# A change to a kernel

A Trainium2 kernel in raw Bass. Each change is traced through the code before it is run; then its result is given, and at the end why.

## The inputs

From the reference program:

~~~python
D_MODEL = 1024
BATCH = 1
SEQ = 512
DEPTH = 2
DEC_BATCH = 8
DEC_SEQ = 8
PAST_LEN = 4096
PAGE_SIZE = 128
N_MIXERS = 2
N_MLSTM = (DEPTH + 1) // 2
N_S5 = DEPTH // 2
M_HEADS = 8
QK_DIM = D_MODEL // 2
V_DIM = D_MODEL
DK = QK_DIM // M_HEADS
DV = V_DIM // M_HEADS
MLSTM_CHUNK = 64
IN_COLS = 2 * QK_DIM + 2 * V_DIM + 2 * M_HEADS
S5_GROUP = 16
S5_GROUPS = D_MODEL // S5_GROUP
S5_STATE = 64
DT_MIN = 0.001
DT_MAX = 0.1
D_FF = 4 * D_MODEL
EPS = 1e-6
kernel_name = "mlstm_s5_hybrid_decode_step"
~~~

The reference program's inputs, by name, type and shape:

~~~text
x_prompt: float32 [1, 512, 1024]
x_sample: float32 [8, 8, 1024]
state_mlstm_C: float32 [1, 8, 8, 64, 128]
state_mlstm_n: float32 [1, 8, 8, 64]
state_mlstm_m: float32 [1, 8, 8]
state_s5_re: float32 [1, 8, 64, 64]
state_s5_im: float32 [1, 8, 64, 64]
norm_mix_g: float32 [2, 1024]
norm_ffn_g: float32 [2, 1024]
norm_final_g: float32 [1024]
mlstm_w_in: float32 [1, 1024, 3088]
mlstm_b_i: float32 [1, 8]
mlstm_b_f: float32 [1, 8]
mlstm_head_norm_g: float32 [1, 1024]
mlstm_w_out: float32 [1, 1024, 1024]
s5_lambda_re: float32 [1, 64, 64]
s5_lambda_im: float32 [1, 64, 64]
s5_log_dt: float32 [1, 64]
s5_b_re: float32 [1, 64, 64, 16]
s5_b_im: float32 [1, 64, 64, 16]
s5_c_re: float32 [1, 64, 16, 64]
s5_c_im: float32 [1, 64, 16, 64]
s5_d: float32 [1, 1024]
s5_w_glu: float32 [1, 1024, 2048]
ffn_w_up: float32 [2, 1024, 4096]
ffn_w_down: float32 [2, 4096, 1024]
~~~

## The kernel

This version passes the check below. Parts that the changes do not touch are left out, as marked.

~~~python
from contextlib import ExitStack
import numpy as np
import concourse.bass as bass
from concourse import mybir
ALU = mybir.AluOpType
ACT = mybir.ActivationFunctionType
F32 = mybir.dt.float32
F32R = mybir.dt.float32r
P = 128
D = 1024
KT = D // P
B = 8
T = 8
TS = B * T
L = 512
N = TS + L
HN = N // 2
COLS = N // T
# ... lines 19 to 24 left out
FF = 4
G = 64
GC = 16
SP = 64
GP = G // 2
# ... lines 30 to 37 left out
I_FFN = (33, 113)
I_GLU = 97
HID0 = (8, 48)
N_SLABS = 177
V_MIX0, V_MIX1, V_FFN0, V_FFN1, V_FIN, V_HEAD, V_SKIP = range(7)
def build(nc, x_prompt, x_sample, st_C, st_n, st_m, st_re, st_im, g_mix, g_ffn, g_fin, w_in, b_i, b_f,
          g_head, w_out, lam_re, lam_im, log_dt, b_re, b_im, c_re, c_im, s5_d, w_glu, w_up, w_down,
          y_prompt, y_sample, p_C, p_n, p_m, p_re, p_im, s_C, s_n, s_m, s_re, s_im):
# ... lines 46 to 51 stand in the diff
    slab_up = [w_up[l].rearrange("(k p) c -> p k c", p=P) for l in range(2)]
    slab_down = [w_down[l].rearrange("(f k p) c -> p f k c", p=P, k=KT) for l in range(2)]
    ctx = ExitStack()
    with ctx:
        def sb(name, shape, dt=F32, stack=None):
            return (stack or ctx).enter_context(nc.sbuf_tensor(name, shape, dt))
# ... lines 58 to 62 left out
        acc = sb("acc", [P, N])
        sqb = sb("sqb", [P, N])
        ident = sb("ident", [P, P])
# ... lines 66 to 69 left out
        cT = sb("cT", [P, 2, GP, GC])
# ... lines 71 to 74 left out
        gs = sb("gs", [8, 32])
# ... lines 76 to 81 left out
        with ExitStack() as late_taps:
            late = sb("late", [P, 2, KT, N], stack=late_taps)
# ... lines 84 to 111 left out
        with ExitStack() as s5_mem:
            EC = sb("EC", [P, GP, SP], stack=s5_mem)
            ES = sb("ES", [P, GP, SP], stack=s5_mem)
            bb = sb("bb", [P, 2, GP, GC], stack=s5_mem)
            PW = sb("PW", [P, 3, T + 1, GP], stack=s5_mem)
            CA = sb("CA", [P, 2, GP, T + 1, GC], stack=s5_mem)
            CT = CA[:].rearrange("p r g j c -> p (r g j c)")
            srow = sb("srow", [P, 4, P], stack=s5_mem)
            prow = sb("prow", [2 * GP, P], stack=s5_mem)
            h0 = sb("h0", [P, 2, B, GP], stack=s5_mem)
            with ExitStack() as ffn_mem:
                rbuf = sb("rbuf", [P, N], stack=ffn_mem)
                tbuf = sb("tbuf", [P, N], stack=ffn_mem)
                qbuf = sb("qbuf", [P, N], stack=ffn_mem)
                braw = sb("braw", [P, 2, GP, GC], stack=ffn_mem)
                braw_row = braw[:, 1].rearrange("p g c -> p (g c)")
                dsel = braw_row[:, 96:112]
                dterm = braw[:, 0, 0:KT, :]
# ... lines 130 to 137 stand in the diff
                hP = sb("hP", [P, 2, GP], stack=s5_run)
                R2 = sb("R2", [P, COLS], stack=s5_run)
            with ExitStack() as glu_mem:
                gbuf = sb("gbuf", [P, N], stack=glu_mem)
                sbuf = sb("sbuf", [P, N], stack=glu_mem)
# ... lines 143 to 151 left out
        with ExitStack() as s5_a:
            U2 = sb("U2", [P, G, COLS], stack=s5_a)
            with ExitStack() as un_mem:
                unat = sb("unat", [P, KT, N], stack=un_mem)
            GT = sb("GT", [P, 2, 8, P], stack=s5_a)
            MT = sb("MT", [P, 2, 8, P], stack=s5_a)
            hN = sb("hN", [P, 2, B, GP], stack=s5_a)
# ... lines 159 to 165 stand in the diff
        with ExitStack() as fin_mem:
            xf = sb("xf", [P, KT, N], stack=fin_mem)
            ybuf = sb("ybuf", [P, NB, D], stack=fin_mem)
        finished = [ys] + [ybuf[:, i] for i in range(NB)]
        ps = ctx.enter_context(nc.psum_tensor("ps", [P, 8, 512], F32))
# ... lines 171 to 178 left out
        def sems(names):
            return [ctx.enter_context(nc.semaphore(n)) for n in names.split()]
        (x_in, vec_in, lam_in, craw_in, nrow_in, gate_in, b_in, st5_in) = sems(
            "x_in vec_in lam_in craw_in nrow_in gate_in b_in st5_in")
        (dve_step, act_step, pool_step) = sems(
            "dve_step act_step pool_step")
        (const_done, xt_done, x_ready, vec_pe, vec_ready, lam_pe, lam_act, lam_dve, craw_pe, craw_ready) = sems(
            "const_done xt_done x_ready vec_pe vec_ready lam_pe lam_act lam_dve craw_pe craw_ready")
        (whi_done, w_ready, slab_done) = sems(
            "whi_done w_ready slab_done")
        (sq_done, sq0_done, sq7_done, acc_done, xhi_done, xg_ready, stat_done, rms_done, R_ready) = sems(
            "sq_done sq0_done sq7_done acc_done xhi_done xg_ready stat_done rms_done R_ready")
        (scaled, squared, hhi_done, hid_ready) = sems(
            "scaled squared hhi_done hid_ready")
        (gate_pe, gate_act, am_ready, q4_clear, q4_ready, m_ready, dec_rhs, tk_pe, ex_ready) = sems(
            "gate_pe gate_act am_ready q4_clear q4_ready m_ready dec_rhs tk_pe ex_ready")
        (att_const, kv_done, kv_act, kv_dve, osig_act, osig_ready, us_done, us_arg, us_exp, es_ready) = sems(
            "att_const kv_done kv_act kv_dve osig_act osig_ready us_done us_arg us_exp es_ready")
        (u_done, s_done, exp_done, p_done, p_masked) = sems(
            "u_done s_done exp_done p_done p_masked")
        (qblk_ready, ncol_ready, pv_done, ot_act, ot_ready, ssq_done, ms_ready, rstd_ready, htok_ready,
         ht_done, hf_ready) = sems(
            "qblk_ready ncol_ready pv_done ot_act ot_ready ssq_done ms_ready rstd_ready htok_ready ht_done "
            "hf_ready")
        (kws_ready, upa_done, upb_done, cb_done, c_new, n_pe, n_rows) = sems(
            "kws_ready upa_done upb_done cb_done c_new n_pe n_rows")
        (bb_done, pool_pre, taps_done, kt_act, taps_set, taps_out, h0_act) = sems(
# ... lines 206 to 220 stand in the diff
            def link(self, ins):
                self.n += 1
                ins.then_inc(self.own, 1)
                self.eng.wait_ge(self.own, self.n)
        def load_slab(sp, base, j, src):
# ... lines 226 to 228 left out
            sp.dma_start(raw[:, s], src).then_inc(raw_in[s], 16)
        def split_hi(act, base, j):
# ... lines 231 to 233 left out
            act.wait_ge(raw_in[s], 16 * (base // 2 + 1) + 16 * j)
            nc.scalar.activation(whi[:, s], raw[:, s], ACT.Copy).then_inc(whi_done, 1)
        def split_lo(dve, base, j):
            s = base % 2
            dve.wait_ge(whi_done, base + 1 + 2 * j)
            nc.vector.tensor_tensor(wlo[:, s], raw[:, s], whi[:, s].bitcast(F32),
                                    ALU.subtract).then_inc(w_ready, 1)
        def product(pe, base, j, rhs, ready=None, ks=range(KT)):
            s = base % 2
            hi, lo = rhs
            if 0 in ks:
                pe.wait_ge(w_ready, base + 1 + 2 * j)
                if base >= 2:
                    pe.wait_ge(ps_free[s], base // 2 + j)
            for k in ks:
                if ready:
                    pe.wait_ge(ready[0], ready[1] + k + 1)
                for n, (w, a) in enumerate(((whi, hi), (whi, lo), (wlo, hi))):
                    for c in range(2):
                        last = nc.tensor.matmul(ps[:, 2 * s + c, 0:HN], w[:, s, k, :],
                                                a[:, k, c * HN:(c + 1) * HN],
                                                start=(k == 0 and n == 0), stop=(k == KT - 1 and n == 2))
            if KT - 1 in ks:
                last.then_inc(slab_done, 1)
# ... lines 258 to 276 left out
        def wait_x(eng, stage, q, j=0):
            if stage == 0:
                eng.wait_ge(x_ready, q + 1)
            else:
                base, step = X_SLABS[stage]
                base += step * q
                eng.wait_ge(ps_free[base % 2], base // 2 + 1 + step * j)
# ... lines 284 to 288 left out
        def prep_lo(dve, k, n, v):
            dve.wait_ge(xhi_done, KT * n + 1 + k)
            nc.vector.scalar_tensor_tensor(tile(xg_lo, k), tile(x, k), gain(v, k), tile(xg_hi, k).bitcast(F32),
                                           ALU.mult, ALU.subtract).then_inc(xg_ready, 1)
        sq0 = (sqb[:], qkvo[:, 23])
        ACC0 = (0, 8, 16, 23, 31, 38)
        def square_sums(pool, stage):
            n0 = ACC0[stage]
            if stage:
                wait_x(pool, stage, 0)
                nc.gpsimd.tensor_tensor(acc[:], x[:, 0], x[:, 0], ALU.mult).then_inc(acc_done, 1)
            for k in range(1, ACC0[stage + 1] - n0):
                pool.wait_ge(acc_done, n0 + k)
                if stage:
                    wait_x(pool, stage, k)
                    nc.gpsimd.tensor_tensor(sqb[:], x[:, k], x[:, k], ALU.mult).then_inc(sq_done, 1)
                    pool.wait_ge(sq_done, n0 - KT - (stage - 1) + k)
                    sq = sqb[:]
                else:
                    pool.wait_ge(sq0_done, k)
                    sq = sq0[k % 2]
                nc.gpsimd.tensor_tensor(acc[:], acc[:], sq, ALU.add).then_inc(acc_done, 1)
# ... lines 311 to 317 stand in the diff
        OFF = [0, 512, 1024, 896]
        block = ctx.enter_context(nc.Block())
        @block.sync
        def _(sp):
# ... lines 322 to 330 left out
            with nc.allow_non_contiguous_dma(reason="80 numbers"):
                sp.dma_start(gs[:, M0:M0 + B], st_m[0].rearrange("b h -> h b")).then_inc(gate_in, 16)
                sp.dma_start(gs[:, BI:BI + 1], b_i.rearrange("a h -> h a")).then_inc(gate_in, 16)
                sp.dma_start(gs[:, BF:BF + 1], b_f.rearrange("a h -> h a")).then_inc(gate_in, 16)
# ... lines 335 to 347 left out
            def load_state(h):
# ... lines 349 to 351 left out
                else:
                    sp.wait_ge(c_out[s], 16 * 3 * (h // 2))
                for b2 in range(2):
                    sp.dma_start(Cst[b2 * DK:(b2 + 1) * DK, s, :, 0:DV],
                                 st_C[0, b2::2, h].rearrange("b d e -> d b e")).then_inc(c_in[s], 16)
# ... lines 357 to 359 left out
            with nc.allow_non_contiguous_dma(reason="72 numbers"):
                sp.dma_start(s_m[0].rearrange("b h -> h b"), gs[:, MPT:MPT + B]).then_inc(out_done, 16)
                sp.dma_start(p_m[0].rearrange("b h -> h b"), gs[:, MPT + B:MPT + B + 1]).then_inc(out_done, 16)
            for h in range(H):
                s = h % 2
                sp.wait_ge(c_new, h + 1)
                for b2 in range(2):
                    sp.dma_start(s_C[0, b2::2, h].rearrange("b d e -> d b e"),
                                 Cst[b2 * DK:(b2 + 1) * DK, s, :, 0:DV]).then_inc(c_out[s], 16)
                sp.dma_start(p_C[0, 0, h], CP[:, s, :]).then_inc(c_out[s], 16)
# ... lines 370 to 378 left out
            def ffn_loads(l):
                up, down = I_FFN[l], I_FFN[l] + 8
# ... lines 381 to 395 left out
                with sp.Fori(0, 4) as j:
                    for q in range(2):
                        load_slab(sp, down + 48 + q, j, slab_down[l][:, FF - 1, :, bass.ds(q * P + j * (2 * P), P)])
            sp.wait_ge(out_done, 16 * 11)
            for s in range(2):
                sp.wait_ge(c_out[s], 16 * 3 * 4)
            for ri, a in enumerate((b_re, b_im)):
                for g2 in range(2):
                    sp.dma_start(braw[g2 * SP:(g2 + 1) * SP, ri],
                                 a[0].rearrange("(a b) p c -> b p a c", b=2)[g2]).then_inc(b_in, 16)
            for hf in range(2):
                for ri, a in enumerate((st_re, st_im)):
                    sp.dma_start(srow[:, 2 * ri + hf, :],
                                 a[0].rearrange("b (a g) p -> (b a) (g p)", g=2)[hf * P:(hf + 1) * P]).then_inc(st5_in, 16)
            ffn_loads(0)
            def load_u(half):
                sp.wait_ge(u_out, 16 * 4 * (half + 1))
                g = slice(half * G // 2, (half + 1) * G // 2)
# ... lines 414 to 427 stand in the diff
                    sp.wait_ge(taps_set, 1)
                    sp.dma_start(d_taps.rearrange("(k p) c -> p k c", p=P), ktap[:]).then_inc(taps_out, 16)
            load_u(1)
            def load_taps(k):
                s = k % 2
                if 2 <= k < KT - 2:
                    sp.wait_ge(sy_done, k - 1)
                for i in range(T):
                    sp.dma_start(taps_of[k][i * GC:(i + 1) * GC],
                                 d_taps[k * P:(k + 1) * P, i * GC:i * GC + P].rearrange("(g c) m -> c g m", c=GC)).then_inc(mt_in[s] if k < KT - 2 else late_in[s], 16)
# ... lines 438 to 443 stand in the diff
            def fetch_y(n):
                sp.wait_ge(y2_out[n % 2], 16 * T * (n // 2 + 1))
                for k in groups[n]:
                    if k >= 2:
                        sp.wait_ge(gel_done, k - 1)
                    if k == 1:
                        sp.wait_ge(r2_pe, 1)
                    sp.dma_start(yn[k % 2], d_y[k * P:(k + 1) * P].rearrange("p t b -> p (t b)")).then_inc(yn_in[k % 2], 16)
            for n, group in enumerate(groups):
# ... lines 453 to 458 stand in the diff
                    sp.dma_start(d_y[first * P:(last + 1) * P].rearrange("(g c) t b -> t c g b", c=GC)[i],
                                 U2[i * GC:(i + 1) * GC, 8 * first:8 * last + 8, :]).then_inc(y2_out[n % 2], 16)
                fetch_y(n)
            for i in range(2):
                load_slab(sp, I_GLU + 2 + i, 0, slab_glu[:, :, P + D * (1 - i):2 * P + D * (1 - i)])
            sp.wait_ge(ssend_rows, 1)
            for hf in range(2):
                for ri, a in enumerate((s_re, s_im)):
                    sp.dma_start(a[0].rearrange("b (a g) p -> (b a) (g p)", g=2)[hf * P:(hf + 1) * P],
                                 srow[:, 2 * ri + hf, :]).then_inc(out_done, 16)
            for ri, a in enumerate((p_re, p_im)):
                sp.dma_start(a[0, 0].rearrange("(a g) p -> a (g p)", g=2), prow[ri * GP:(ri + 1) * GP, :]).then_inc(out_done, 16)
# ... lines 471 to 481 left out
            sp.wait_ge(c_out[0], 16 * 3 * 4)
            sp.wait_ge(c_out[1], 16 * 3 * 4)
        @block.gpsimd
        def _(pool):
# ... lines 486 to 517 left out
            for h in range(H):
                nc.gpsimd.tensor_scalar(qkvo[:, 16 + h], qkvo[:, 16 + h], 1.0, 0.5, ALU.add, ALU.mult).then_inc(osig_ready, 1)
# ... lines 520 to 527 left out
            def n_column(h):
                pool.wait_ge(c_in[h % 2], 32 * (h // 2 + 1))
# ... lines 530 to 532 left out
            nc.gpsimd.tensor_tensor(es, es, Msk[:].unsqueeze(1).to_broadcast([TS, H, TS]), ALU.mult).then_inc(es_ready, 1)
# ... lines 534 to 545 left out
            def keys(h):
# ... lines 547 to 554 left out
                nc.gpsimd.tensor_tensor(Kblk[:, s], Kws[0:TS, s, 0, :].unsqueeze(1).to_broadcast([TS, B, DK]),
                                        MB[:].unsqueeze(2).to_broadcast([TS, B, DK]), ALU.mult).then_inc(kws_ready, 1)
# ... lines 557 to 583 left out
            for s in range(2):
                pool.wait_ge(c_out[s], 16 * 3 * 4)
            pool.wait_ge(hid_ready, 8)
# ... lines 587 to 590 left out
            while n < SP:
                step = [t[:, :, n - 1:n].to_broadcast([P, GP, n]) for t in (EC, ES)]
                tmp = [CT[:, i * GP * 32:i * GP * 32 + GP * n].rearrange("p (g c) -> p g c", c=n) for i in range(2)]
# ... lines 594 to 599 left out
            for m in (1, 2, 4):
                step = [PW[:, i, m:m + 1, :].to_broadcast([P, m, GP]) for i in range(2)]
                tmp = [ptmp[:, i, 0:m * GP].rearrange("p (m g) -> p m g", m=m) for i in range(2)]
# ... lines 603 to 606 left out
            tmp = [ptmp[:, i, 0:GP * GC].rearrange("p (g c) -> p g c", g=GP) for i in range(2)]
# ... lines 608 to 610 left out
            own.link(nc.gpsimd.tensor_tensor(dsel, braw_row[:, 64:80], braw_row[:, 80:96], ALU.add))
            own.link(nc.gpsimd.tensor_tensor(dterm, dsel.unsqueeze(1).to_broadcast([P, KT, GC]),
                                             vec[:, V_SKIP, :].unsqueeze(2).to_broadcast([P, KT, GC]), ALU.mult))
            for k in range(KT):
                g = slice(4 * k, 4 * k + 4)
                c = [cT[:, ri, g, :].unsqueeze(2).to_broadcast([P, 4, T + 1, GC]) for ri in range(2)]
                a = [PW[:, v, :, g].rearrange("p j g -> p g j").unsqueeze(3).to_broadcast([P, 4, T + 1, GC]) for v in range(3)]
                tmp = [ptmp[:, i].rearrange("p (g j c) -> p g j c", g=4, c=GC) for i in range(2)]
                t = nc.gpsimd.tensor_tensor
                t(tmp[0], c[0], a[0], ALU.mult)
                own.link(t(tmp[1], c[1], a[1], ALU.mult))
                own.link(t(CA[:, 0, g], tmp[0], tmp[1], ALU.subtract))
# ... lines 623 to 628 stand in the diff
            for g2 in range(2):
                hf = slice(g2 * SP, (g2 + 1) * SP)
# ... lines 631 to 672 stand in the diff
                last = nc.gpsimd.tensor_tensor(hN[:, ri], hN[:, ri], tmp[2 + ri], ALU.add)
                if not ri:
                    own.link(last)
            last.then_inc(pool_pre, 1)
            pool.wait_ge(pool_pre, 1)
# ... lines 678 to 680 left out
        def _(act):
# ... lines 682 to 699 left out
            for k in range(KT):
                prep_hi(act, k, 0, 0, 0, V_MIX0)
                if k == 0:
                    nc.scalar.activation(acc[:], x[:, 0], ACT.Square).then_inc(acc_done, 1)
# ... lines 704 to 720 left out
            nc.scalar.activation(gs[:, DEC:DEC + B], gs[:, DEC:DEC + B], ACT.Exp).then_inc(gate_act, 1)
# ... lines 722 to 732 left out
            nc.scalar.activation(dcy[DK:P], ps[DK:P, 6, 0:64].rearrange("p (h b c) -> p h b c", h=H, c=2)[:, :, :, 1],
                                 ACT.Copy).then_inc(ex_ready, 1)
            act.wait_ge(ps_free[0], 12)
            act.wait_ge(ps_free[1], 11)
# ... lines 737 to 739 left out
            act.wait_ge(ps_free[1], 12)
            act.wait_ge(ps_free[0], 13)
            nc.scalar.activation(qkvo[:, 22:24, :], qkvo[:, 22:24, :], ACT.Tanh, scale=0.5).then_inc(osig_act, 1)
            for i in range(0, 12, 2):
                act.wait_ge(kv_done, i + 1)
                r = 2 * (i % 4)
                if i < 4:
                    nc.scalar.activation(Ktok[:, 1:5, i, :], ps[:, r, :].rearrange("p (i c) -> p i c", i=NB), ACT.Copy)
                    nc.scalar.activation(Ktok[0:TS, 0, i, :], ps[0:TS, r + 1, 0:P], ACT.Copy).then_inc(kv_act, 1)
                else:
                    nc.scalar.activation(Vtok[:, 1:5, i - 4, 0:DV], ps[:, r, :].rearrange("p (i c) -> p i c", i=NB), ACT.Copy)
                    nc.scalar.activation(Vtok[0:TS, 0, i - 4, 0:DV], ps[0:TS, r + 1, 0:P], ACT.Copy).then_inc(kv_act, 1)
# ... lines 752 to 760 left out
            def head_hi(h):
                act.wait_ge(hf_ready, h + 1)
                nc.scalar.activation(hid_hi[:, h], qkvo[:, 16 + h], ACT.Copy).then_inc(hhi_done, 1)
# ... lines 764 to 766 left out
            for h in range(H + 1):
# ... lines 768 to 776 left out
                if h < H:
# ... lines 778 to 782 left out
                    nc.scalar.activation(Is[:], ps[0:TS, 5, 2 * E1:3 * E1], ACT.Copy, scale=EX[0:TS, 0, 64 + h:65 + h]).then_inc(ot_act, 1)
# ... lines 784 to 787 left out
            nc.scalar.activation(TK[0:H, 1, 0:DK], ps[0:H, 7, 0:DK], ACT.Copy).then_inc(n_rows, 1)
            with act.Fori(0, 4) as j:
# ... lines 790 to 792 left out
            def up_act(base, j, e, n, first=False):
                s = base % 2
                act.wait_ge(slab_done, base + 1 + 2 * j)
                nc.scalar.activation(halves(rbuf[:]), slab_ps(s), ACT.Relu).then_inc(ps_free[s], 1)
                split_hi(act, base + 2, j)
                if first:
                    rms(act, 1 + n)
                act.wait_ge(scaled, 32 * n + 1 + e)
# ... lines 801 to 815 stand in the diff
                    up_act(base, j, e, l, first)
                    nc.scalar.activation(tile(hid_hi, k), qbuf[:], ACT.Copy).then_inc(hhi_done, 1)
                for e in range(2):
                    tile_up(up + e, 0, e, e, e == 0)
# ... lines 820 to 832 stand in the diff
                    act.wait_ge(taps_done, 1)
                    nc.scalar.activation(h0[:].rearrange("p r b g -> p (r b g)"), ps[:, 4, :], ACT.Copy).then_inc(h0_act, 1)
                    for r in range(2):
# ... lines 836 to 843 stand in the diff
                    for q in range(2):
                        split_hi(act, down + 50 + q, j)
            act.wait_ge(out_done, 16 * 11)
            for s in range(2):
                act.wait_ge(c_out[s], 16 * 3 * 4)
            ffn_act(0)
            def gelu(k):
                act.wait_ge(yn_in[k % 2], 16 * (k // 2 + 1))
                act.wait_ge(hid_ready, HID0[1] - KT + k)
                nc.scalar.activation(blocks(yv[:]), steps(yn[k % 2]), ACT.Gelu_apprx_tanh).then_inc(gel_done, 1)
                act.wait_ge(gel_done, k + 1)
                if k >= KT - 2:
                    act.wait_ge(sy_done, KT)
                nc.scalar.activation(hid_hi[:, k], yv[:], ACT.Copy).then_inc(hhi_done, 1)
# ... lines 858 to 865 stand in the diff
                    nc.scalar.activation(U2[:, 8 * k:8 * k + 8, :].rearrange("p (q a) b -> p a q b", a=2),
                                         ps[:, 6:8, 0:4 * COLS].rearrange("p a (q b) -> p a q b", q=4),
                                         ACT.Copy).then_inc(yev_ready, 1)
                for k in GELUS.get(i, ()):
                    gelu(k)
            act.wait_ge(ssend_pe, 1)
            nc.scalar.activation(srow[:].rearrange("p a b -> p (a b)"), ps[:, 4, :], ACT.Copy)
            nc.scalar.activation(prow[:], ps[0:2 * GP, 5, 0:P], ACT.Copy).then_inc(ssend_rows, 1)
            with act.Fori(0, 4) as j:
                for q in range(2):
# ... lines 876 to 878 left out
                    act.wait_ge(ps_free[0], I_GLU // 2 + 1 + q + 2 * j)
                    nc.scalar.activation(halves(gbuf[:]), slab_ps(1), ACT.Tanh, scale=0.5).then_inc(ps_free[1], 1)
# ... lines 881 to 890 left out
            for i in range(5):
                n = TS if i == 0 else P
                act.wait_ge(yt_done, i + 1)
                nc.scalar.activation(finished[i][:, 0:512], ps[0:n, YB[i], :], ACT.Copy, scale=fin[0:n, i:i + 1]).then_inc(y_act, 1)
        @block.vector
        def _(dve):
# ... lines 897 to 928 left out
            def scale_in(base, j, t):
                s = base % 2
                dve.wait_ge(slab_done, base + 1 + 2 * j)
                V.tensor_tensor(halves(tile(qkvo, t)), slab_ps(s), halves(R[:]), ALU.mult).then_inc(ps_free[s], 1)
# ... lines 933 to 974 left out
            V.tensor_tensor(gs[:, DEC:DEC + B], u[:, T - 1:TS:T], gs[:, M0:M0 + B], ALU.add).then_inc(m_ready, 1)
            V.tensor_copy(Q4[96:104, 0:TS], gw[:, GT1, 0:TS]).then_inc(q4_ready, 1)
            def c_columns(ri):
                dve.wait_ge(craw_pe, ri + 1)
                for g2 in range(2):
                    hf = slice(g2 * SP, (g2 + 1) * SP)
# ... lines 981 to 1020 left out
            V.tensor_tensor(gw[:, LF, 0:64].rearrange("k (h b) -> k h b", h=H),
                            ident[0:8, 0:8].unsqueeze(2).to_broadcast([8, H, B]),
                            gs[:, DEC:DEC + B].unsqueeze(1).to_broadcast([8, H, B]), ALU.mult).then_inc(dec_rhs, 1)
# ... lines 1024 to 1056 left out
            def states_b(h):
                dve.wait_ge(upb_done, h + 1)
                if h >= 2:
                    dve.wait_ge(c_out[h % 2], 16 * 3 * (h // 2))
# ... lines 1061 to 1070 left out
            def gated_lo(h):
                dve.wait_ge(hhi_done, h + 1)
                V.tensor_tensor(hid_lo[:, h], qkvo[:, 16 + h], hid_hi[:, h].bitcast(F32), ALU.subtract).then_inc(hid_ready, 1)
            dve.wait_ge(us_done, 1)
            V.tensor_tensor(Es.rearrange("s (h t) -> s h t", h=H), ps[0:TS, 7, :].rearrange("s (h t) -> s h t", h=H),
                            TK[0:TS, 0, 0:H].unsqueeze(2).to_broadcast([TS, H, TS]), ALU.add).then_inc(us_arg, 1)
# ... lines 1077 to 1080 left out
            def head_norm(h):
# ... lines 1082 to 1087 left out
                V.tensor_scalar(st5[:, 4, :], st5[:, 3, :], 1.0 / DV, EPS, ALU.mult, ALU.add).then_inc(ms_ready, 1)
# ... lines 1089 to 1093 left out
            for h in range(H + 1):
# ... lines 1095 to 1104 left out
                if h < H:
                    dve.wait_ge(ot_act, h + 1)
                    V.tensor_tensor(OT[0:TS, 0, :], ps[0:TS, 5, E1:2 * E1], Is[:], ALU.add).then_inc(ot_ready, 1)
# ... lines 1108 to 1110 left out
            def add_down(base, j, m):
                s = base % 2
                dve.wait_ge(slab_done, base + 1 + 2 * j)
                V.tensor_tensor(halves(tile(x, m)), halves(tile(x, m)), slab_ps(s), ALU.add).then_inc(ps_free[s], 1)
# ... lines 1115 to 1119 left out
            def ffn_dve(l):
                up, down = I_FFN[l], I_FFN[l] + 8
                def tile_up(base, j, e, k, first=False):
                    s = base % 2
                    if first:
                        split_lo(dve, base + 2, j)
                        inv_rms(dve, 1 + l)
                    dve.wait_ge(ps_free[s], base // 2 + 1 + j)
                    V.tensor_tensor(tbuf[:], rbuf[:], R[:], ALU.mult).then_inc(scaled, 1)
                    if not first:
                        split_lo(dve, base + 2, j)
                    dve.wait_ge(hhi_done, HID0[l] + 1 + e)
                    V.tensor_tensor(tile(hid_lo, k), qbuf[:], tile(hid_hi, k).bitcast(F32),
                                    ALU.subtract).then_inc(hid_ready, 1)
# ... lines 1134 to 1173 left out
            def states(k):
# ... lines 1175 to 1179 left out
                dve.wait_ge(v_done, k + 1)
# ... lines 1181 to 1184 left out
                if k == 0:
                    dve.wait_ge(u_out, 16 * KT)
                own.link(V.tensor_copy(hN[:, :, :, g].rearrange("p r b g -> p r g b"), v0))
                V.tensor_tensor(rot[:, 0], rot[:, 0], rot[:, 1], ALU.add)
                V.tensor_tensor(rot[:, 2], rot[:, 2], rot[:, 3], ALU.subtract).then_inc(h_ready, 1)
                dve.wait_ge(h_ready, k + 1)
# ... lines 1191 to 1197 left out
                if k >= 2:
                    dve.wait_ge(sy_done, k - 1)
# ... lines 1200 to 1202 left out
                V.tensor_copy(hP[:, :, g], Hst[:, s, :, :, COLS]).then_inc(hst_ready, 1)
            def gelu_lo(k):
                dve.wait_ge(hhi_done, HID0[1] - KT + 1 + k)
                V.tensor_tensor(hid_lo[:, k], yv[:], hid_hi[:, k].bitcast(F32), ALU.subtract).then_inc(hid_ready, 1)
            dve.wait_ge(s5_set, 1)
# ... lines 1208 to 1214 left out
            with dve.Fori(0, 4) as j:
                for q in range(2):
                    base = I_GLU + 2 * q
                    split_lo(dve, base + 2, 2 * j)
                    dve.wait_ge(ps_free[1], base // 2 + 1 + 2 * j)
                    V.tensor_scalar(sbuf[:], gbuf[:], 1.0, 0.5, ALU.add, ALU.mult).then_inc(sig_done, 1)
# ... lines 1221 to 1226 left out
                    V.tensor_tensor(tile(x, k), tile(x, k), tb2[:], ALU.add).then_inc(ps_free[0], 1)
# ... lines 1228 to 1239 left out
        def _(pe):
            pe.wait_ge(const_done, 1)
            pe.wait_ge(vec_in, 16 * 5)
            nc.tensor.transpose(ps[:, 4, 0:56], vrow[:], ident[0:56, 0:56]).then_inc(vec_pe, 1)
            pe.wait_ge(nrow_in, 16 * 8)
            nc.tensor.transpose(ps[:, 7, 0:32], nrow[:], ident[0:32, 0:32]).then_inc(vec_pe, 1)
            pe.wait_ge(x_in, 16 * 5)
            for k in range(KT):
# ... lines 1248 to 1252 left out
                nc.tensor.transpose(ps[:, r + 1, 0:TS], xtok[0:TS, 0, k * P:(k + 1) * P],
                                    ident[0:TS, 0:TS]).then_inc(xt_done, 1)
            pe.wait_ge(x_ready, KT - 1)
            pe.wait_ge(const_done, 2)
            xg, hid = (xg_hi, xg_lo), (hid_hi, hid_lo)
# ... lines 1258 to 1301 left out
            pe.wait_ge(ps_free[0], 13)
            pe.wait_ge(ps_free[1], 12)
            pe.wait_ge(ex_ready, 2)
            for i in range(12):
# ... lines 1306 to 1313 left out
                nc.tensor.transpose(ps[0:TS, r + 1, 0:P], qkvo[:, 4 + i, 0:TS], ident[:]).then_inc(kv_done, 1)
# ... lines 1315 to 1331 left out
            def heads_out(h):
# ... lines 1333 to 1338 left out
                nc.tensor.transpose(ps[:, 7, 448:512], Htok[0:TS, 0, :], ident[0:TS, 0:TS]).then_inc(ht_done, 1)
# ... lines 1340 to 1403 left out
            nc.tensor.transpose(ps[0:H, 7, 0:DK], nP[:], ident[0:DK, 0:DK]).then_inc(n_pe, 1)
            for i in range(2):
                product(pe, I_OUT + i, 0, hid, (hid_ready, 0), (KT - 1,))
            with pe.Fori(0, 3) as j:
                for q in range(2):
                    product(pe, 27 + q, j, hid)
            def taps():
                pe.wait_ge(bb_done, 1)
                for k in range(KT):
                    for q in range(4):
                        g = 4 * k + q
                        for ri in range(2):
                            last = nc.tensor.matmul(ps[32 * q:32 * q + 32, 6 + k // 4, k % 4 * P:(k % 4 + 1) * P],
                                                    bblk[:, ri, g].rearrange("p a c -> p (a c)"),
                                                    CA[:, ri, g, 0:T, :].rearrange("p j c -> p (j c)"),
                                                    start=(ri == 0), stop=(ri == 1))
                pe.wait_ge(st5_in, 64)
# ... lines 1421 to 1435 stand in the diff
                product(pe, up, 0, xg, (xg_ready, KT * (1 + l)))
                stats(pe, 1 + 2 * l)
                product(pe, up + 1, 0, xg)
# ... lines 1439 to 1464 stand in the diff
                for q in range(4):
# ... lines 1466 to 1472 stand in the diff
                s = k % 2
                pe.wait_ge(hst_ready, k + 1)
                if k < KT - 2:
                    pe.wait_ge(mt_in[s], 16 * T * (k // 2 + 1))
                else:
                    pe.wait_ge(late_in[s], 16 * T)
                if k:
                    pe.wait_ge(yev_ready, k)
                for q in range(4):
                    o = [ps[:, 6 + g2, q * COLS:(q + 1) * COLS] for g2 in range(2)]
                    for g2 in range(2):
                        nc.tensor.matmul(o[g2], taps_of[k][:, 2 * q + g2, :], U2[:, 8 * k + 2 * q + g2, :], start=True, stop=False)
                    for ri in range(2):
                        for g2 in range(2):
                            st = slice(g2 * SP, (g2 + 1) * SP)
                            last = nc.tensor.matmul(o[g2], CA[st, ri, 4 * k + q, 1:T + 1, :].rearrange("p j c -> p (j c)"),
                                                    Hst[st, s, ri, q, 0:COLS], start=False, stop=(ri == 1))
                last.then_inc(sy_done, 1)
            pe.wait_ge(ps_free[0], I_GLU // 2 + 1)
            pe.wait_ge(ps_free[1], I_GLU // 2)
# ... lines 1493 to 1511 stand in the diff
                    answers(i - 1)
            pe.wait_ge(pool_pre, 1)
            for i in range(4):
                nc.tensor.transpose(ps[:, 4, i * P:(i + 1) * P], hN[:, i // 2].rearrange("p b g -> p (b g)")[:, i % 2 * P:(i % 2 + 1) * P], ident[:])
            nc.tensor.transpose(ps[0:2 * GP, 5, 0:P], hP[:].rearrange("p r g -> p (r g)"), ident[:]).then_inc(ssend_pe, 1)
            for ks in (range(KT - 1), (KT - 1,)):
                for i in range(2):
                    product(pe, I_GLU + i, 0, hid, (hid_ready, HID0[1] - KT), ks)
            with pe.Fori(0, 7) as j:
                for q in range(2):
                    product(pe, I_GLU + 2 + q, j, hid)
# ... lines 1523 to 1526 left out
            for c in range(0, N, 64):
                hf, i = (0, 0) if c == 0 else ((c - TS) // 64 % 2, 1 + (c - TS) // P)
# ... lines 1529 to 1533 left out
            pe.wait_ge(ps_free[0], N_SLABS // 2 + 1)
            pe.wait_ge(ps_free[1], N_SLABS // 2)
# ... lines 1536 to 1564 left out
~~~

## The check

Each version is built for the chip and then run in the instruction-level simulator with its race detector on. The run must end, and the outputs must be finite and agree with the reference within bounds. A version can fail by a data race, a semaphore race, a deadlock, NaN or inf, wrong values, a read of memory that it has not written, or a refusal by the build. The simulator fills memory that was never written with NaN and refuses most reads of bytes that still belong to an earlier tile.

## Change 1, to the kernel above

~~~diff
--- before.py
+++ after.py
@@ -46,6 +46,7 @@
     d_taps = nc.dram_tensor("d_taps", (D, TAPS), F32, kind="Internal").ap()
     d_u = nc.dram_tensor("d_u", (D, T, COLS), F32, kind="Internal").ap()
     d_y = nc.dram_tensor("d_y", (D, T, COLS), F32, kind="Internal").ap()
+    d_gain = nc.dram_tensor("d_gain", (KT, 2, P, 4 * P), F32, kind="Internal").ap()
     slab_in = w_in[0].rearrange("(k p) c -> p k c", p=P)
     slab_out = w_out[0].rearrange("(k p) c -> p k c", p=P)
     slab_glu = w_glu[0].rearrange("(k p) c -> p k c", p=P)
@@ -130,8 +131,6 @@
                 ptmp = sb("ptmp", [P, 2, N], stack=ffn_mem)
             rowsel = ptmp[:, 0, 0:11 * GC]
             with ExitStack() as s5_run:
-                GS = sb("GS", [P, 2, 4, T * GC], stack=s5_run)
-                gtmp = sb("gtmp", [P, 4, T * GC], stack=s5_run)
                 rot = sb("rot", [P, 4, 4, SP], stack=s5_run)
                 rho = sb("rho", [P, 4, SP], stack=s5_run)
                 Hst = sb("Hst", [P, 2, 2, 4, COLS + 1], stack=s5_run)
@@ -159,7 +158,14 @@
         yn, yv = (sqb[:], R[:]), acc
         taps_of = [MT[:, k % 2] for k in range(KT - 2)] + [
             late[:, i, KT - 2:KT].rearrange("p a n -> p (a n)")[:, 0:8 * P].rearrange("p (g m) -> p g m", g=8) for i in range(2)]
-        gains_by = (GS[:], cT[:].rearrange("p r (q j) c -> p r q (j c)", q=4))
+        gains_by = (ptmp[:].rearrange("p r n -> p (r n)")[:, 0:2 * 4 * P].rearrange("p (r q c) -> p r q c", r=2, q=4),
+                    cT[:].rearrange("p r (q j) c -> p r q (j c)", q=4))
+        gtmp = braw_row.rearrange("p (q c) -> p q c", q=4)
+        staged = (acc[:, 0:4 * P], sqb[:, 0:4 * P])
+        GT_LATE = {2: (0, 2), 3: (1, 2), 4: (0, 4), 5: (1, 4)}
+        gains_of = [GT[:, k % 2] if k not in GT_LATE else
+                    late[:, GT_LATE[k][0], GT_LATE[k][1]:GT_LATE[k][1] + 2].rearrange("p a n -> p (a n)")[:, 0:8 * P]
+                    .rearrange("p (g m) -> p g m", g=8) for k in range(KT)]
         with ExitStack() as taps_mem:
             bblk = sb("bblk", [P, 2, GP, 2, GC], stack=taps_mem)
             ktap = sb("ktap", [P, KT, TAPS], stack=taps_mem)
@@ -206,15 +212,15 @@
             "bb_done pool_pre taps_done kt_act taps_set taps_out h0_act")
         (u_ready, u_out, row_sel, r2_pe, r2_act, r2_ready, un_ready) = sems(
             "u_ready u_out row_sel r2_pe r2_act r2_ready un_ready")
-        (s5_set, gs_ready, gt_done, gt_ready, v_done, h_ready, hst_ready, sy_done, yev_ready, gel_done) = sems(
-            "s5_set gs_ready gt_done gt_ready v_done h_ready hst_ready sy_done yev_ready gel_done")
+        (s5_set, gs_ready, gt_done, gt_staged, gt_out, v_done, h_ready, hst_ready, sy_done, yev_ready, gel_done) = sems(
+            "s5_set gs_ready gt_done gt_staged gt_out v_done h_ready hst_ready sy_done yev_ready gel_done")
         (ssend_pe, ssend_rows, sig_done, glu_done) = sems(
             "ssend_pe ssend_rows sig_done glu_done")
         (fin_pe, fin_act, fin_ready, xf_ready, yt_done, y_act, y_dve, y_out, out_done) = sems(
             "fin_pe fin_act fin_ready xf_ready yt_done y_act y_dve y_out out_done")
-        raw_in, ps_free, c_in, c_out, u2_in, mt_in, late_in, yn_in, y2_out = (
+        raw_in, ps_free, c_in, c_out, u2_in, mt_in, late_in, yn_in, y2_out, gt_in, gt_late = (
             [ctx.enter_context(nc.semaphore(f"{n}{s}")) for s in range(2)]
-            for n in ("raw_in", "ps_free", "c_in", "c_out", "u2_in", "mt_in", "late_in", "yn_in", "y2_out"))
+            for n in ("raw_in", "ps_free", "c_in", "c_out", "u2_in", "mt_in", "late_in", "yn_in", "y2_out", "gt_in", "gt_late"))
         class Steps:
             def __init__(self, eng, own):
                 self.eng, self.own, self.n = eng, own, 0
@@ -311,7 +317,6 @@
         def last_squares(dve, stage):
             wait_x(dve, stage, KT - 1)
             nc.vector.tensor_tensor(R[:], x[:, KT - 1], x[:, KT - 1], ALU.mult).then_inc(sq7_done, 1)
-        GB = (6, 2, 0, 2, 0, 2, 0, 2)
         GELUS = {4: (0,), 5: (1,), 6: (2,), 7: (3, 4), 8: (5,), 9: (6,), 10: (7,)}
         GELU_LOS = {4: (0,), 5: (1,), 7: (2, 3, 4), 8: (5,), 9: (6,), 10: (7,)}
         YB = (0, 2, 6, 0, 2)
@@ -414,14 +419,28 @@
                 for i in range(T):
                     sp.dma_start(U2[i * GC:(i + 1) * GC, g, :],
                                  d_u.rearrange("(g c) t b -> t c g b", c=GC)[T - 1 - i, :, g]).then_inc(u2_in[half], 16)
+            def load_gains(k):
+                if k in GT_LATE:
+                    landed = gt_late[k % 2]
+                else:
+                    landed = gt_in[k % 2]
+                    if k < 2:
+                        sp.wait_ge(u_out, 16 * 4)
+                        sp.wait_ge(gt_out, 16 * 2 * KT)
+                    else:
+                        sp.wait_ge(v_done, k - 5)
+                sp.dma_start(gains_of[k].rearrange("p (r q) c -> p r (q c)", r=2),
+                             d_gain[k].rearrange("r p c -> p r c")).then_inc(landed, 16)
             for k in range(KT):
                 if k < 6:
                     load_slab(sp, I_FFN[0] + 58 + k, 0, slab_down[0][:, FF - 1, :, (k + 2) * P:(k + 3) * P])
                 else:
                     load_slab(sp, I_GLU + k - 6, 0, slab_glu[:, :, D * (7 - k):D * (7 - k) + P])
-                if k == 4:
+                if k == 5:
                     sp.wait_ge(taps_out, 16)
                     load_u(0)
+                    load_gains(0)
+                    load_gains(1)
                 sp.wait_ge(u_ready, k + 1)
                 sp.dma_start(d_u[k * P:(k + 1) * P].rearrange("p t b -> p (t b)"), unat[:, k]).then_inc(u_out, 16)
                 if k == 3:
@@ -438,6 +457,8 @@
             load_taps(0)
             load_taps(1)
             sp.wait_ge(slab_done, I_GLU)
+            for k in GT_LATE:
+                load_gains(k)
             load_taps(KT - 2)
             load_taps(KT - 1)
             groups = ((0, 1), (2, 3), (4,), (5,), (6,), (7,))
@@ -453,6 +474,9 @@
                 for k in group:
                     if k + 2 < KT - 2:
                         load_taps(k + 2)
+                if n == 0:
+                    load_gains(6)
+                    load_gains(7)
                 first, last = group[0], group[-1]
                 sp.wait_ge(yev_ready, last + 1)
                 for i in range(T):
@@ -623,6 +647,27 @@
                 t(tmp[0], c[0], a[2], ALU.mult)
                 own.link(t(tmp[1], c[1], a[0], ALU.mult))
                 own.link(t(CA[:, 1, g], tmp[0], tmp[1], ALU.subtract))
+            def gains(k):
+                g = slice(4 * k, 4 * k + 4)
+                v = [bb[:, ri, g, :].unsqueeze(2).to_broadcast([P, 4, T, GC]) for ri in range(2)]
+                a = [PW[:, ri, 0:T, g].rearrange("p j g -> p g j").unsqueeze(3).to_broadcast([P, 4, T, GC]) for ri in range(2)]
+                gs = gains_by[k % 2]
+                re, im, tmp = (t.rearrange("p g (j c) -> p g j c", c=GC) for t in (gs[:, 0], gs[:, 1], gtmp))
+                t = nc.gpsimd.tensor_tensor
+                if k:
+                    pool.wait_ge(gs_ready, k)
+                    pool.wait_ge(gt_staged, 2 * k)
+                    pool.wait_ge(gt_out, 16 * 2 * k)
+                if k >= 2:
+                    pool.wait_ge(gt_done, k - 1)
+                t(re, v[0], a[0], ALU.mult)
+                own.link(t(tmp, v[1], a[1], ALU.mult))
+                own.link(t(re, re, tmp, ALU.subtract))
+                t(im, v[0], a[1], ALU.mult)
+                own.link(t(tmp, v[1], a[0], ALU.mult))
+                t(im, im, tmp, ALU.add).then_inc(gs_ready, 1)
+            for k in range(KT):
+                gains(k)
             pool.wait_ge(slab_done, I_FFN[0] + 56)
             own.link(nc.gpsimd.memset(bblk[:], 0.0))
             own.link(nc.gpsimd.memset(ktap[:, :, 0:PAD], 0.0))
@@ -631,42 +676,20 @@
                 last = nc.gpsimd.tensor_copy(bblk[hf, :, :, g2, :], bb[hf])
             last.then_inc(bb_done, 1)
             pool.wait_ge(bb_done, 1)
-            def gains(k):
-                g = slice(4 * k, 4 * k + 4)
-                v = [bb[:, ri, g, :].unsqueeze(2).to_broadcast([P, 4, T, GC]) for ri in range(2)]
-                a = [PW[:, ri, 0:T, g].rearrange("p j g -> p g j").unsqueeze(3).to_broadcast([P, 4, T, GC]) for ri in range(2)]
-                gs = gains_by[k % 2]
-                re, im, tmp = (t.rearrange("p g (j c) -> p g j c", c=GC) for t in (gs[:, 0], gs[:, 1], gtmp[:]))
-                t = nc.gpsimd.tensor_tensor
-                if k:
-                    pool.wait_ge(gs_ready, k)
-                if k >= 2:
-                    pool.wait_ge(gt_done, k - 1)
-                t(re, v[0], a[0], ALU.mult)
-                own.link(t(tmp, v[1], a[1], ALU.mult))
-                own.link(t(re, re, tmp, ALU.subtract))
-                t(im, v[0], a[1], ALU.mult)
-                own.link(t(tmp, v[1], a[0], ALU.mult))
-                t(im, im, tmp, ALU.add).then_inc(gs_ready, 1)
-            pool.wait_ge(hid_ready, HID0[0] + 32)
-            gains(0)
             pool.wait_ge(kt_act, 2)
             own_tap = ktap[:, :, PAD:PAD + GC]
             nc.gpsimd.tensor_tensor(own_tap, own_tap, dterm, ALU.add).then_inc(taps_set, 1)
-            gains(1)
+            pool.wait_ge(gt_done, KT)
             own.link(nc.gpsimd.memset(rowsel, 0.0))
             nc.gpsimd.memset(rowsel[:, 7 * GC:8 * GC], 1.0).then_inc(row_sel, 1)
+            pool.wait_ge(gt_out, 16 * 2 * KT)
             square_sums(pool, 2)
             pool.wait_ge(r2_pe, 1)
             own.link(nc.gpsimd.memset(Hst[:, :, :, :, B:B + 1], 0.0))
             nc.gpsimd.memset(rho[:], 0.0).then_inc(s5_set, 1)
-            for k in range(2, KT):
-                gains(k)
             pool.wait_ge(h_ready, KT)
-            pool.wait_ge(gt_done, KT)
-            pool.wait_ge(gs_ready, KT)
             a8 = [PW[:, ri, T:T + 1, :].to_broadcast([P, B, GP]) for ri in range(2)]
-            tmp = [GS[:, i // 2, 2 * (i % 2):2 * (i % 2) + 2, :].rearrange("p a b -> p (a b)").rearrange("p (b g) -> p b g", b=B)
+            tmp = [cT[:].rearrange("p r g c -> p (r g c)")[:, i * B * GP:(i + 1) * B * GP].rearrange("p (b g) -> p b g", b=B)
                    for i in range(4)]
             cmul(tmp[2], tmp[3], a8, (h0[:, 0], h0[:, 1]), tmp)
             for ri in range(2):
@@ -801,15 +824,13 @@
                 nc.scalar.activation(qbuf[:], tbuf[:], ACT.Square).then_inc(squared, 1)
                 act.wait_ge(squared, 32 * n + 1 + e)
                 return nc.scalar.activation
-            def gains_out(k):
-                s = k % 2
-                act.wait_ge(gt_done, k + 1)
-                if k >= 2:
-                    act.wait_ge(v_done, k - 1)
-                elif k == 0:
-                    act.wait_ge(u_out, 16 * 4)
-                nc.scalar.activation(GT[:, s].rearrange("p (r q) c -> p r (q c)", r=2), ps[:, GB[k]:GB[k] + 2, :],
-                                     ACT.Copy).then_inc(gt_ready, 1)
+            def gains_out(k, i):
+                act.wait_ge(gt_done, k + 1 + 2 * i)
+                for ri in range(2):
+                    nc.scalar.activation(staged[ri], ps[:, 6 + ri, :], ACT.Copy).then_inc(gt_staged, 1)
+                act.wait_ge(gt_staged, 2 * k + 2 + 4 * i)
+                for ri in range(2):
+                    act.dma_start(d_gain[bass.ds(k + 2 * i, 1), ri].rearrange("k p c -> p (k c)"), staged[ri]).then_inc(gt_out, 16)
             def ffn_act(l):
                 up, down = I_FFN[l], I_FFN[l] + 8
                 def tile_up(base, j, e, k, first=False):
@@ -820,13 +841,24 @@
                 with act.Fori(1, 4) as j:
                     for q in range(2):
                         tile_up(up + q, j, q + 2 * j, q + 2 * j)
-                with act.Fori(0, FF - 1) as f:
+                def middle(f):
                     with act.Fori(0, 4) as j:
                         for q in range(2):
                             split_hi(act, down + 2 + q, 8 * f + j)
-                    with act.Fori(0, 4) as j:
-                        for q in range(2):
-                            tile_up(up + 16 + q, 8 * f + j, 8 + q + 8 * f + 2 * j, q + 2 * j)
+                if l == 0:
+                    for f in range(FF - 1):
+                        middle(f)
+                        with act.Fori(0, 2) as i:
+                            for q in range(4):
+                                tile_up(up + 16 + 16 * f + q, 2 * i, 8 + 8 * f + q + 4 * i, q + 4 * i)
+                                if f and q % 2:
+                                    gains_out(4 * (f - 1) + q // 2, i)
+                else:
+                    with act.Fori(0, FF - 1) as f:
+                        middle(f)
+                        with act.Fori(0, 4) as j:
+                            for q in range(2):
+                                tile_up(up + 16 + q, 8 * f + j, 8 + q + 8 * f + 2 * j, q + 2 * j)
                 if l == 0:
                     for q in range(3):
                         split_hi(act, down + 50 + q, 0)
@@ -836,8 +868,6 @@
                         nc.scalar.activation(ktap[:, 4 * r:4 * r + 4, PAD:TAPS], ps[:, 6 + r, :].rearrange("p (k c) -> p k c", k=4),
                                              ACT.Copy).then_inc(kt_act, 1)
                     for q in range(3, KT):
-                        if q == 6:
-                            gains_out(0)
                         split_hi(act, down + 50 + q, 0)
                     return
                 with act.Fori(0, 3) as j:
@@ -858,8 +888,6 @@
             act.wait_ge(r2_pe, 1)
             nc.scalar.activation(R2[:], ps[:, 6, 0:COLS], ACT.Sqrt, bias=eps[:, 0:1], scale=1.0 / D).then_inc(r2_act, 1)
             for i in range(KT + 3):
-                if i + 1 < KT:
-                    gains_out(i + 1)
                 if 0 <= i - 1 < KT:
                     k = i - 1
                     act.wait_ge(sy_done, k + 1)
@@ -1421,15 +1449,11 @@
                 for i in range(4):
                     last = nc.tensor.transpose(ps[:, 4, i * P:(i + 1) * P], srow[:, i, :], ident[:])
                 last.then_inc(taps_done, 1)
-            def gains_turn(k):
-                pe.wait_ge(gs_ready, k + 1)
-                if k == 0:
-                    pe.wait_ge(kt_act, 2)
-                elif k >= 3:
-                    pe.wait_ge(gt_ready, k - 1)
+            def gains_turn(k, i):
+                pe.wait_ge(gs_ready, k + 1 + 2 * i)
                 for ri in range(2):
                     for q in range(4):
-                        last = nc.tensor.transpose(ps[:, GB[k] + ri, q * P:(q + 1) * P], gains_by[k % 2][:, ri, q, :], ident[:])
+                        last = nc.tensor.transpose(ps[:, 6 + ri, q * P:(q + 1) * P], gains_by[k % 2][:, ri, q, :], ident[:])
                 last.then_inc(gt_done, 1)
             def ffn_pe(l):
                 up, down = I_FFN[l], I_FFN[l] + 8
@@ -1439,26 +1463,37 @@
                 with pe.Fori(0, 3) as j:
                     for q in range(2):
                         product(pe, up + 2 + q, j, xg)
-                with pe.Fori(0, FF - 1) as f:
+                def middle(f):
                     product(pe, down, 8 * f, hid, (hid_ready, HID0[l] + 8 * f))
                     product(pe, down + 1, 8 * f, hid)
                     with pe.Fori(0, 3) as j:
                         for q in range(2):
                             product(pe, down + 2 + q, 8 * f + j, hid)
-                    with pe.Fori(0, 4) as j:
-                        for q in range(2):
-                            product(pe, up + 16 + q, 8 * f + j, xg)
+                if l == 0:
+                    for f in range(FF - 1):
+                        middle(f)
+                        with pe.Fori(0, 2) as i:
+                            for q in range(4):
+                                product(pe, up + 16 + 16 * f + q, 2 * i, xg)
+                                if f and q % 2:
+                                    gains_turn(4 * (f - 1) + q // 2, i)
+                else:
+                    with pe.Fori(0, FF - 1) as f:
+                        middle(f)
+                        with pe.Fori(0, 4) as j:
+                            for q in range(2):
+                                product(pe, up + 16 + q, 8 * f + j, xg)
                 product(pe, down + 48, 0, hid, (hid_ready, HID0[l] + 24))
                 for i in range(1, KT):
                     if l == 0 and i == 3:
                         taps()
-                    if l == 0 and i == 4:
-                        gains_turn(0)
                     product(pe, down + 48 + i, 0, hid)
             ffn_pe(0)
             def block_sums(k):
-                s = k % 2
-                pe.wait_ge(gt_ready, k + 1)
+                if k in GT_LATE:
+                    pe.wait_ge(gt_late[k % 2], 16 * (k // 2))
+                else:
+                    pe.wait_ge(gt_in[k % 2], 16 * (1 + (k > 1)))
                 if k:
                     pe.wait_ge(h_ready, k)
                 pe.wait_ge(un_ready, k + 1)
@@ -1466,7 +1501,7 @@
                     for g2 in range(2):
                         hf = slice(g2 * SP, (g2 + 1) * SP)
                         for ri in range(2):
-                            last = nc.tensor.matmul(ps[hf, 4 + ri, q * COLS:(q + 1) * COLS], GT[:, s, 4 * ri + q, hf],
+                            last = nc.tensor.matmul(ps[hf, 4 + ri, q * COLS:(q + 1) * COLS], gains_of[k][:, 4 * ri + q, hf],
                                                     U2[:, 8 * k + 2 * q + g2, :], start=True, stop=True)
                 last.then_inc(v_done, 1)
             def answers(k):
@@ -1493,19 +1528,15 @@
             pe.wait_ge(acc_done, ACC0[3])
             pe.wait_ge(sq7_done, 1)
             pe.wait_ge(row_sel, 1)
-            pe.wait_ge(gt_ready, 1)
             for i in range(T):
                 hf, c = slice(i // 4 * 64, i // 4 * 64 + 64), (7 - i % 4) * GC
                 for a in (acc, R):
                     last = nc.tensor.matmul(ps[hf, 6, 0:COLS], rowsel[:, c:c + 64], a[:, T - 1 - i::T],
                                             start=(i % 4 == 0 and a is acc), stop=(i % 4 == 3 and a is R))
             last.then_inc(r2_pe, 1)
-            gains_turn(1)
             pe.wait_ge(h0_act, 1)
             pe.wait_ge(r2_act, 1)
             for i in range(KT + 1):
-                if 0 < i < KT - 1:
-                    gains_turn(i + 1)
                 if i < KT:
                     block_sums(i)
                 if i:
~~~

### Trace

1. Hunks in order.
- New DRAM `d_gain` (8, 2, 128, 512).
- `GS` and `gtmp` leave `s5_run`.
- `gains_by[0]` becomes `ptmp`, `gtmp` becomes `braw_row`, `staged` is `acc`/`sqb` columns 0:512. `gains_of` is `GT` for k 0, 1, 6, 7 and pieces of `late` for 2 to 5.
- Semaphores: `gt_ready` out; `gt_staged`, `gt_out`, `gt_in[2]`, `gt_late[2]` in. `GB` goes.
- SP: `load_gains`; `load_u(0)` moves from k == 4 to k == 5; late gains load after `slab_done` 97; gains 6 and 7 at n == 0.
- Pool: all `gains(k)` before `bblk`; final scratch is `cT`.
- ACT: `gains_out(k, i)` copies banks 6/7 to `staged`, then DMAs out; FFN 0 loops restructured.
- PE: `gains_turn(k, i)` into banks 6/7; same restructure; `block_sums` waits on `gt_in`/`gt_late`.

2. Restructured slab indices. Old: `up + 16 + q, 8 * f + j`, slab 49+q+16f+2j. New: `up + 16 + 16 * f + q, 2 * i`, slab 49+16f+q+4i with q 0..3. For f=0, i=0: 49 to 52; i=1: 53 to 56. For f=2, i=1, q=3: 88, as before. `raw_in` target `16 * (base // 2 + 1) + 16 * j` for base 51, j=2 is 448, and slab 55 gives 16*(27+1)=448. The `scaled` ordinal `8 + 8 * f + q + 4 * i` ends at 31. These counts match.

3. Gains handshake. PE turns: f=1 gives k=0,1 then 2,3; f=2 gives 4,5,6,7. May PE overwrite banks 6/7 before ACT has read them? For k=3, PE waits `gs_ready` 4. Pool reached that after `gt_staged` 6 and `gt_out` 96, so gains 0 to 2 are copied and stored. The same chain protects `staged` from ACT's next copy. `gains_by` reuse is covered by `gt_done` k-1. `gt_out` has only the two DMAs of one k in flight, and its target is the full total, so that count is exact.

4. After gain 7: `taps()` writes banks 6/7 with only `bb_done`, and pool required just `gt_staged` 14 there. Is ACT's last copy ordered? Before `taps()` at i=3, PE runs slab 91 (`down + 50`), needing `w_ready`, hence `whi_done` from `split_hi(act, down + 50 + q, 0)`. That activation is issued after `gains_out`, and the Trainium skill's PSUM page states that ScalarE's queue is strict FIFO. Ordered.

5. Scratch aliases. `ptmp` has 1152 columns, 1024 used; the last CA step is linked before `gains(0)`. `rowsel` overlaps it, and `pool.wait_ge(gt_done, KT)` stands before the memset. `gtmp` lies in `braw[:, 1]`, while live `dterm` lies in `braw[:, 0]`; `dsel` was already consumed by a linked op. `acc` and `sqb` are rewritten in `square_sums(pool, 2)` behind `gt_out` 256. The final `tmp` needs 4*256=1024 columns and `cT` has 1024; PE's reads ended at `gt_done` 8.
The R2 matmuls into bank 6 lost `gt_ready`, but `row_sel` follows pool's `kt_act` 2. Closed.

6. `late` pieces. The allocation of `hid_hi`/`hid_lo` is left out; `gelu`'s wait for `sy_done` KT at k >= 6 suggests that `late` overlays them. Gains 2 to 5 occupy tiles 2 to 5. `gelu(2)` runs at i=6 after `sy_done` 6, by which PE has issued `block_sums(6)` ahead of `answers(5)`, so the reads of gains 2 to 5 are over. `GT[:, 0]` for k=6 waits `v_done` 1, and k=7 waits 2. Those reuses close.

7. SP's `u_out`. Before: `if k == 4` ran `load_u(0)`, whose `sp.wait_ge(u_out, 16 * 4 * (half + 1))` is 64. At that point stores of `unat` tiles 0, 1, 2, 3 had been issued, 4*16=64, so all four had to land. ACT's old wait for 64 was exact too, since SP issued store 4 only after that wait.
Now: SP trips k=0..4 each execute `sp.dma_start(d_u[k * P:(k + 1) * P]...).then_inc(u_out, 16)`. At k=5 the code waits `taps_out` 16, then `u_out` 64. Five stores are issued, so the possible total is 80. Does anything force store 4 to come last, or stores 0..3 to finish first? `taps_out` belongs to the taps store, `load_slab` works on weights, and `u_ready` k+1 speaks of the producer of `unat`, not of the stores. But the taps store was issued behind stores 0..3 on SP's queue and runs on all 16 engines, so `taps_out` 16 shows that they have landed.
The DMA page says completion is not FIFO per issuing engine, and that two DMAs in flight sharing one semaphore let a later one's increments fill an earlier wait. Without `taps_out`, stores 0, 1, 2 and parts of stores 3 and 4 could make 64 while store 3 is open.

8. What follows that wait: `U2[..., g]` is read from `d_u` groups 0..31, rows 0..511, which include rows 384..511 of store 3. `load_gains(0)` and `load_gains(1)` repeat `sp.wait_ge(u_out, 16 * 4)`. If `GT` overlays `unat`, as the closed `un_mem` implies, `GT[:, 1]` occupies elements 1024..2047, reaching tile 3 (elements 1728..2303), which store 3 reads. Both uses stand behind `taps_out` 16, so they are protected.

9. `gt_late`. `for k in GT_LATE: load_gains(k)` issues 2, 3, 4, 5 with no wait between them. `gt_late[0]` takes 16 from k=2 and 16 from k=4; `gt_late[1]` takes 16 from 3 and 16 from 5. PE's `block_sums(2)` waits `gt_late[0]` at 16 * (2 // 2) = 16. Parts of both loads can meet this while `gains_of[2]` is incomplete. Is load 4 held back until PE has passed it? Its branch only sets `landed = gt_late[k % 2]`; no wait. `block_sums(3)` has the same flaw. The waits for 4 and 5, at 32, are full totals and sound. `gt_in` is exact: load 6 follows `v_done` 1, after PE passed the first target.

10. Deadlock. Pool's gains need ACT and PE turns in f=1 and f=2; pool's next wait, `slab_done` 89, comes after all eight. SP's `gt_out` 256 precedes only unat stores 5 to 7, and its producers lie in FFN 0's middle loops. No cycle appears.
The DMA operand `d_gain[bass.ds(...), ri]` merges a unit dimension with 512 contiguous columns; whether the builder accepts this is not visible.

11. Weighing. The handshake, banks and scratch hold. One wait is below the sum of increments that can be in flight, `gt_late` 16 of 32; `u_out` 64 of 80, met first, stands behind `taps_out` 16. The `gt_late` wait is ambiguous on any schedule, since nothing orders the competing increments with the wait. The forecast is that the detector reports a semaphore race, on `gt_late`.

Verdict before the run: it fails with a semaphore race (chance of passing: 12 in 100).

### Result

The version failed with a semaphore race.

~~~text
SemaphoreRace: PE (I-7900) waits for semaphore $237 gt_late0 >= 16, which can be met by SP (I-387) (incremented it to 16) and also by SP (I-389) (incremented it to 32): on hardware the wait may pass after either.
~~~

## Trying a fix

Step 9 found it: `gt_late0` >= 16 is PE's wait in `block_sums(2)`; SP's I-387 and I-389 are loads 2 and 4. `gt_late[1]` has the same flaw with loads 3 and 5. Step 7's `u_out` 64 of 80 gets a wait ahead of store 4 too.

~~~diff
--- before.py
+++ after.py
@@ -423,4 +423,6 @@
                 if k in GT_LATE:
                     landed = gt_late[k % 2]
+                    if k >= 4:
+                        sp.wait_ge(landed, 16)
                 else:
                     landed = gt_in[k % 2]
@@ -437,4 +439,6 @@
                 else:
                     load_slab(sp, I_GLU + k - 6, 0, slab_glu[:, :, D * (7 - k):D * (7 - k) + P])
+                if k == 4:
+                    sp.wait_ge(u_out, 16 * 4)
                 if k == 5:
                     sp.wait_ge(taps_out, 16)
~~~

Loads 4 and 5 now start after loads 2 and 3 have given their 16, so PE's waits for 16 are safe. Store 4 likewise follows the 64 of stores 0 to 3, which covers `load_u(0)` and both early gain loads. Each new wait needs only DMAs already issued, so no cycle arises. The remaining risk is an overlap in left-out allocations or lines that the first report hid. Chance of passing: 80 in 100.

The patched version passed the check.

The run confirms that the patched version passes; it was not run on a chip. The patch cures the fault: load 4 cannot start before load 2 has landed, nor load 5 before load 3. It gives up the overlap within each pair, and SP's later loads stand behind those waits. A semaphore of its own for each late load, in `load_gains` and `block_sums`, would avoid that. No run tested the patch without the `u_out` hunk, so the runs do not show that the kernel needs it; by step 7 `taps_out` already covers stores 0 to 3.

## Why change 1 failed

The deciding rule is in the message: a wait may not be open to two different increments. An increment that it did not count is safe when ordered after the wait or after the increments counted. The DMA page of the Trainium skill gives the hardware reason: increments of two DMAs in flight on one semaphore can fill a wait before the first has fully landed. So a chip could be harmed: PE could read `gains_of[2]` before all its bytes arrive.

Before the change no DMA was involved. ACT's `gains_out` copied each gain into `GT` and raised `gt_ready` by 1, in order on one engine, and PE waited for `k + 1`.

The trace in hindsight. The forecast was right, and step 9 decided it.

Step 11 ranks `u_out` as "met first". The wait does stand earlier in SP's order, but the reported race is `gt_late0`, and the message does not name `u_out`. SP passed that wait before it issued I-387 and I-389, and no race was reported there. Five stores make 80 against a wait for 64, but `taps_out` 16 had shown that stores 0 to 3 had landed. In the patched version store 4 is issued only after the 64 of stores 0 to 3.

Step 6 rests on an allocation of `hid_hi` that is left out. Step 7 does not see the body of `load_slab`. Step 10 leaves the `d_gain` operand open; the build accepted it.

Step 10 is wrong that SP's `gt_out` 256 precedes only unat stores 5 to 7. The `load_slab` calls of trips k=6 and k=7 (`I_GLU + k - 6`, slabs 97 and 98) and the rest of SP's program stand behind that wait too. Slabs 97 and 98 are used only after FFN 0's middle loops, so they add no cycle.

To carry over. When a change issues several DMAs onto one semaphore, list for each wait the increments that it does not count. Each of them must be ordered after the wait or after the increments that the wait counts, unless increments that the waiter already knows to have landed meet the wait. Where one is ordered after neither, a semaphore of its own, a raised target that counts it, or a wait before the later DMA mends it. The same check is due when a wait is moved past one more store that raises its semaphore.
